# A change to a kernel

A Trainium2 kernel in raw Bass. Each change is traced through the code before it is run; then its result is given, and at the end why.

## The inputs

From the reference program:

~~~python
D_MODEL = 1024
BATCH = 1
SEQ = 2048
DEPTH = 1
DEC_BATCH = 8
DEC_SEQ = 16
PAST_LEN = 512
CHUNK = 64
D_MIX = D_MODEL
D_A = D_MIX // 2
G_A = 4
C_A = D_A // G_A
GMLP_BLOCK = 128
D_B = D_MIX - D_A
H_B = 4
DK = D_B // H_B
DV = DK
CONV_W = 4
D_QKV = 3 * D_B
DN_CHUNK = 64
D_FF = -(-8 * D_MODEL // (3 * 256)) * 256
D_IN = 2 * D_A + 4 * D_B + 2 * H_B
EPS = 1e-6
kernel_name = "hymba_gmlp_gated_deltanet_stream_step"
_drawn_inputs = setup_inputs
def setup_inputs(seed: int = 0) -> dict:
    key = jax.random.key(seed)
    ks = jax.random.split(key, 24)
    def nrm(k, shape, s):
        return jax.random.normal(k, shape, jnp.float32) * s
    dt = jnp.exp(jax.random.uniform(ks[7], (DEPTH, H_B), jnp.float32, math.log(1e-3), math.log(1e-1)))
    return {
        "x_prompt": nrm(ks[0], (BATCH, SEQ, D_MODEL), 1.0),
        "x_sample": nrm(ks[1], (DEC_BATCH, DEC_SEQ, D_MODEL), 1.0),
        "state_gdn": nrm(ks[2], (DEPTH, DEC_BATCH, H_B, DK, DV), 0.3),
        "state_conv": nrm(ks[3], (DEPTH, DEC_BATCH, CONV_W - 1, D_QKV), 1.0),
        "w_in": nrm(ks[4], (DEPTH, D_MODEL, D_IN), D_MODEL ** -0.5),
        "conv_w": nrm(ks[5], (DEPTH, CONV_W, D_QKV), CONV_W ** -0.5),
        "a_log": jnp.log(jax.random.uniform(ks[6], (DEPTH, H_B), jnp.float32, 1.0, 16.0)),
        "dt_bias": dt + jnp.log(-jnp.expm1(-dt)),
        "gdn_norm": 1.0 + nrm(ks[8], (DEPTH, DV), 0.05),
        "gmlp_ws": nrm(ks[9], (DEPTH, G_A, GMLP_BLOCK, GMLP_BLOCK), GMLP_BLOCK ** -0.5),
        "gmlp_bs": 1.0 + nrm(ks[10], (DEPTH, G_A, GMLP_BLOCK), 0.05),
        "gmlp_norm": 1.0 + nrm(ks[11], (DEPTH, D_A), 0.05),
        "w_o": nrm(ks[12], (DEPTH, D_MIX, D_MODEL), D_MIX ** -0.5),
        "norm1": 1.0 + nrm(ks[13], (DEPTH, D_MODEL), 0.05),
        "norm2": 1.0 + nrm(ks[14], (DEPTH, D_MODEL), 0.05),
        "w_gate": nrm(ks[15], (DEPTH, D_MODEL, D_FF), D_MODEL ** -0.5),
        "w_up": nrm(ks[16], (DEPTH, D_MODEL, D_FF), D_MODEL ** -0.5),
        "w_down": nrm(ks[17], (DEPTH, D_FF, D_MODEL), D_FF ** -0.5),
        "final_norm": 1.0 + nrm(ks[18], (D_MODEL,), 0.05),
    }
def setup_inputs(seed=0):
    import zlib
    import numpy as np
    out = dict(_drawn_inputs(seed))
    spreads = {}
    factors = {'gdn_norm': 3.014, 'gmlp_bs': 3.867}
    for name, (base, spread) in spreads.items():
        noise = np.random.default_rng([zlib.crc32(name.encode()), seed]).standard_normal(out[name].shape)
        drawn = base * np.exp(spread * noise) if base else spread * noise
        out[name] = __import__('jax').numpy.asarray(drawn.astype(out[name].dtype))
    for name, factor in factors.items():
        out[name] = (out[name] * factor).astype(out[name].dtype)
    return out
~~~

## The kernel

This version passes the check below. Parts that the changes do not touch are left out, as marked.

~~~python
import math
from contextlib import ExitStack
import concourse.bass as bass
from concourse import mybir
P = 128
D_MODEL = 1024
SEQ = 2048
DEC_BATCH, DEC_SEQ = 8, 16
CHUNK = 64
D_A = 512
G_A = 4
C_A = D_A // G_A
# ... lines 13 to 17 left out
LEVELS = 7
LV_P = 6
# ... lines 20 to 25 left out
GROUP = 6
# ... lines 27 to 32 left out
def mix_setup(nc, ctx):
    def sb(name, shape, dt=F32):
        return ctx.enter_context(nc.sbuf_tensor(name, shape, dt))
    return dict(
        ident=sb("ident", [P, P]),
        ones=sb("ones", [P, P]),
        upto=sb("upto", [P, P]),
        after=sb("after", [P, P]),
        link=sb("link", [P, LEVELS, P]),
# ... lines 42 to 45 left out
        neg_a=sb("neg_a", [P, H_B]),
# ... lines 47 to 49 left out
def stream_columns():
    names = [("k", 2 * D_A + D_B), ("q", 2 * D_A), ("v", 2 * D_A + 2 * D_B), ("va", D_A), ("u", 0), ("z", 2 * D_A + 3 * D_B)]
    return {(x, c): col + c * P for x, col in names for c in range(4)}
STREAMS = [(x, c) for x in ("k", "q", "v", "va", "u", "z") for c in range(4)]
ORDER = [("k", 0), ("ba", 0), ("k", 1), ("u", 0), ("k", 2), ("u", 1), ("k", 3), ("va", 0), ("q", 0), ("u", 2), ("q", 1),
         ("va", 1), ("q", 2), ("va", 2), ("q", 3), ("va", 3), ("v", 0), ("v", 1), ("v", 2), ("v", 3), ("u", 3),
         ("z", 0), ("z", 1), ("z", 2), ("z", 3)]
# ... lines 57 to 62 stand in the diff
    KC = D_MODEL // P
    flat = region[:].rearrange("p c n -> p (c n)")
    taken, views = 0, {}
    for name, shape, axes in (
            ("hraw", (KC, MACRO * P), "p (a b) -> p a b"),
# ... lines 68 to 83 left out
        if axes:
            view = view.rearrange(axes, **dict(zip("abcd", shape)))
        views[name] = view
        taken += n
# ... lines 88 to 94 stand in the diff
    ya_bias ya x0 xT0 x1 xT1 ya_out x2 xT2 rest_T dm0 dm1 s0 dm2 o_norm y s1 dm3 s2 s3""".split()
SAMPLE_POOL = "ident ws_zeroed masks lx_zeroed lt0 lt1 lt2".split()
# ... lines 97 to 116 left out
def prompt_phase(nc, sh, region, a, a_s):
    TILES = a["x"].shape[0]
# ... lines 119 to 121 left out
    MACROS = TILES // MACRO
    LV = LV_P
    SMALL = 4
    NI = len(ORDER)
    SLOT = NI
    ITEMS = MACROS * NI
    DONE = TILES - MACRO
    ALL = ITEMS + 2 * DONE
# ... lines 130 to 145 left out
        last = max(i for i in range(NI) if ORDER[i][0] in names and kind(i) == what)
        return 16 * sum(1 for i in range(j * NI + last + 1) if kind(i) == what and nth(i) % 2 == ring)
    with nc.cleanup_on_exit(), ExitStack() as ctx:
# ... lines 149 to 152 left out
        with nc.sbuf_tensor("early", [P, early_columns()], F32) as early:
            first = early_buffers(early)
        bufs = prompt_buffers(region)
        hraw, wraw, cin, conv, plain, ba, xf, h = (
            bufs[x] for x in ("hraw", "wraw", "cin", "conv", "plain", "ba", "xf", "h"))
        rc, yT, lt, LXs, kq_eb, v_rows, k_dec = (bufs[x] for x in ("rc", "yT", "lt", "LX", "kq_eb", "v_rows", "k_dec"))
# ... lines 159 to 163 left out
        ba = ba[:, 0]
        rows_of = [xf, conv.rearrange("p a b -> p (a b)")]
        ssum = sb("ssum", [P, 1])
        rstd = sb("rstd", [P, 1])
        halo = sb("halo", [P, 12, CONV_W - 1])
        z = sb("z", [P, H_B, P])
        va = sb("va", [P, G_A, P])
# ... lines 171 to 174 left out
        gates = sb("gates", [P, 2, 2, MACRO, H_B])
        g_upto = sb("g_upto", [P, 2, H_B, P], F32R)
        decay = sb("decay", [P, H_B, P])
        eb = sb("eb", [P, H_B, P])
# ... lines 179 to 182 left out
        mt = sb("mt", [P, H_B, P])
# ... lines 184 to 186 left out
        LX = [LXs[:, l] for l in range(LV)]
        S = sb("S", [P, H_B, P])
# ... lines 189 to 193 left out
        sq_q = sb("sq_q", [P, H_B, P])
# ... lines 195 to 198 left out
        wsT = sb("wsT", [P, G_A, P])
# ... lines 200 to 218 left out
        xf_s, h_s, conv_in, rows_in, conv_s, cin_s, tails, hT_s = (
            first[x] for x in ("xf", "h", "conv_in", "rows_in", "conv", "cin", "tails", "hT"))
        rows_at = [xf, plain.rearrange("p a b -> p (a b)"), squares, cin.rearrange("p a b -> p (a b)")[:, 0:D_MODEL]]
        h_of = [h, xf_s, h_s, h]
# ... lines 223 to 229 left out
        a_log = sb("a_log", [P, H_B])
# ... lines 231 to 236 left out
        pr = [bank("pr0"), bank("pr1")]
        gb = [bank(f"gb{i}") for i in range(5)]
        gs = bank("gs")
        heads = [x[:].rearrange("p (h i) -> p h i", h=H_B) for x in gb]
# ... lines 241 to 247 stand in the diff
            x_loaded squared ln_x rstd_ready h_ready h_turned hraw_ready hT_hi_ready hT_lo_ready
            w_hi_ready w_lo_ready item_done h_used kept halo_in tapped halo_out plain_ready ba_ready
            ba_turned eb_raw xa_ready nax_ready ex_ready lnx_ready b1_ready beta_ready sp_ready g_ready g_split g_rest
            small_pe gates_ready g_upto_ready
            silu_ready z_ready u_ready va_turned va_ready
            decay_pe eb_pe decay_exp eb_ready decay_ready kq_eb_ready
            k_turned ssk_ready ln_k inv_k_ready root_k_ready beta_n_ready
# ... lines 255 to 272 left out
        sample_x_loaded, sample_set_loaded, sample_ws_loaded, sample_bs_loaded, states_in = (
# ... lines 274 to 277 left out
        sample_pe, sample_act, sample_dve, sample_pool = (
            sem(x) for x in ("sample_pe", "sample_act", "sample_dve", "sample_pool"))
        def counts(names):
            return {x: i + 1 for i, x in enumerate(names)}
        pe_of, act_of, dve_of, pool_of = (counts(x) for x in (SAMPLE_PE, SAMPLE_ACT, SAMPLE_DVE, SAMPLE_POOL))
# ... lines 283 to 289 left out
        def sample_left(eng):
            eng.wait_ge(sample_pe, pe_of["s3"])
            eng.wait_ge(sample_act, act_of["r_o"])
            eng.wait_ge(sample_dve, dve_of["s3"])
            eng.wait_ge(s["lx_zeroed"], 1)
            eng.wait_ge(va_stored, 16)
            eng.wait_ge(tails_stored, 16)
            eng.wait_ge(states_stored, 16 * H_B)
            eng.wait_ge(sample_y_stored, 16)
        def past(eng, semaphore, count):
            if count > 0:
                eng.wait_ge(semaphore, count)
        def levels(t, l):
            return t * LV + l + 1
# ... lines 304 to 307 left out
        def over_heads(mask):
            return mask.rearrange("p (a i) -> p a i", a=1).to_broadcast([P, H_B, P])
# ... lines 310 to 313 left out
            def upto(t, stop):
                while done[0] < (t + MACRO) * SLOT + stop:
                    sample_step(done[0])
                    quarter(done[0] // 4, done[0] % 4)
                    done[0] += 1
# ... lines 319 to 323 left out
        def _(sp):
# ... lines 325 to 379 left out
            def quarter(n, part):
# ... lines 381 to 389 left out
                if part == 1 and ITEMS + DONE + 3 <= n < ALL + 3:
                    store_h2(1, n - 3)
                if part == 3 and ITEMS + DONE + 2 <= n < ALL + 2:
                    store_h2(0, n - 2)
                if part == 3:
                    if 1 <= n <= ITEMS and kind(n - 1) == "plain":
# ... lines 396 to 402 stand in the diff
                    sp.wait_ge(sample_act, act_of["tails2"])
                    sp.dma_start(a_s["new_conv"], tail_rows).then_inc(tails_stored, 16)
                if i in STATES_AT:
                    h_ = STATES_AT.index(i)
                    sp.wait_ge(sample_dve, dve_of[f"s{h_}"])
                    sp.dma_start(a_s["new_gdn"][:, h_].rearrange("b k v -> k b v"), S_s[:, h_]).then_inc(states_stored, 16)
                if i == 55:
                    sp.wait_ge(sample_dve, dve_of["y"])
                    sp.dma_start(a_s["y"][0], yT.rearrange("p c i -> p (c i)")).then_inc(sample_y_stored, 16)
            upto = paced(quarter, sample_step)
            def load_x(m):
                sp.wait_ge(s["h_ready"], m)
# ... lines 415 to 515 left out
        def _(pool):
# ... lines 517 to 556 left out
            pool.wait_ge(sample_pe, pe_of["u"])
            pool.memset(LXs[:, 0:LV_S], 0.0).then_inc(sample_pool, now("lx_zeroed"))
            pool.wait_ge(tails_stored, 16)
            for l in range(LV_S):
                pool.wait_ge(sample_dve, dve_of["mt"])
                if l >= 2:
                    pool.wait_ge(sample_pe, pe_of[f"lx{l - 2}"])
                pool.tensor_tensor(lt[:, l % 2], mt[:], over_heads(sh["link"][:, l + 1, :]), ALU.mult)\
                    .then_inc(sample_pool, now(f"lt{l}"))
# ... lines 566 to 578 stand in the diff
                act.preload_act_table_set("natural_log_exp_and_others")
            def split_weights(n):
                if n < ALL:
                    act.wait_ge(raw_loaded[n % 2], 16 * (n // 2 + 1))
                    past(act, s["item_done"], n - RING_W + 1)
# ... lines 584 to 590 stand in the diff
                    past(act, s["h_used"], 3 * (j - 1) + part + 1)
                else:
                    past(act, s["item_done"], FRESH[j])
                for k in (2 * part, 2 * part + 1):
                    act.activation(hT_hi[:, k], hraw[:, k], ACT.Copy).then_inc(s["hT_hi_ready"], 1)
            def keep_item(n):
                act.wait_ge(s["item_done"], n + 1)
                ring = nth(n) % 2
                if kind(n) == "conv":
                    past(act, s["tapped"], CONV_W * (nth(n) - 1))
                    past(act, s["halo_out"], nth(n) - 1)
                    act.activation(cin[:, ring, CONV_W - 1:CONV_W - 1 + NT], pr[n % 2][:], ACT.Copy).then_inc(s["kept"], 1)
                elif kind(n) == "ba":
                    past(act, s["ba_turned"], n // NI)
                    act.activation(ba, pr[n % 2][:], ACT.Copy).then_inc(s["ba_ready"], 1)
                else:
# ... lines 607 to 627 stand in the diff
                act.wait_ge(sample_act, act_of["squared"])
# ... lines 629 to 634 stand in the diff
                act.wait_ge(sample_dve, dve_of["cin" if j < 2 else "bs"])
                for c in range(4):
                    last = act.activation(cin_s[:, 4 * j + c, :, CONV_W - 1:],
                                          pr[j % 2][:, c * P:(c + 1) * P].rearrange("p (b r) -> p b r", b=B_S), ACT.Copy)
# ... lines 639 to 641 left out
                if j < 2:
                    act.wait_ge(sample_act, act_of[f"silu_{x}"])
                    act.activation(sq[j][:], act3[j][:], ACT.Square).then_inc(sample_act, now(f"sq_{x}"))
            def sample_values():
                act.wait_ge(sample_pe, pe_of["va"])
                act.activation(va[:].rearrange("p g i -> p (g i)"), pr[1][:], ACT.Gelu_apprx_tanh)\
                   .then_inc(sample_act, now("va"))
            def sample_tails():
                act.wait_ge(sample_pe, pe_of["tails"])
                for j in range(3):
                    act.activation(tail_rows[:, j * D_B:(j + 1) * D_B], tail_banks[j][0:B_S * (CONV_W - 1), :], ACT.Copy)\
                       .then_inc(sample_act, now(f"tails{j}"))
# ... lines 654 to 659 stand in the diff
                act.wait_ge(sample_pe, pe_of[product])
                act.activation(dst, src, ACT.Ln, bias=sh["eps"][:], scale=scale).then_inc(sample_act, now(ln))
                act.wait_ge(sample_act, act_of[ln])
                if bias is None:
                    act.activation(dst, dst, ACT.Exp, scale=-0.5).then_inc(sample_act, now(to))
                else:
                    act.activation(dst, dst, ACT.Exp, scale=-0.5, bias=bias).then_inc(sample_act, now(to))
            def sample_level(l):
                act.wait_ge(sample_pe, pe_of[f"lx{l}"])
# ... lines 669 to 675 stand in the diff
                    act.wait_ge(sample_dve, dve_of["nax"])
                    act.activation(small_s[:, 3, :], small_s[:, 2, :], ACT.Exp).then_inc(sample_act, now("ex"))
                    act.wait_ge(sample_act, act_of["ex"])
                    act.activation(small_s[:, 4, :], small_s[:, 3, :], ACT.Ln, bias=1.0).then_inc(sample_act, now("lnx"))
                if i == 5:
                    act.wait_ge(sample_pe, pe_of["decay"])
                    act.activation(decay[:], heads[0], ACT.Exp).then_inc(sample_act, now("decay"))
                    act.wait_ge(sample_pe, pe_of["eb"])
                    act.activation(eb[:], heads[1], ACT.Exp).then_inc(sample_act, now("eb"))
                    act.wait_ge(sample_pe, pe_of["gates"])
                    act.activation(gates_s[:], gb[4][:, 0:gates_s.shape[1]], ACT.Exp).then_inc(sample_act, now("gates"))
# ... lines 687 to 744 left out
            def gates_of(j):
                act.wait_ge(s["small_pe"], j + 1)
                past(act, s["s_ready"], MACRO * (j - 1))
                act.activation(gates[:, j % 2], gs_small, ACT.Exp).then_inc(s["gates_ready"], 1)
# ... lines 749 to 810 left out
            def output_squares(t):
                act.wait_ge(s["o_pe"], t + 1)
                act.wait_ge(s["x_new"], (t + 1) * (LV - 1))
                act.wait_ge(s["lx_pe"], levels(t, LV - 1))
# ... lines 815 to 818 left out
            def slot(t):
# ... lines 820 to 825 left out
                    query_squares(t)
# ... lines 827 to 840 stand in the diff
                            gmlp_squares(t)
# ... lines 842 to 857 left out
                if t >= 0:
# ... lines 859 to 871 stand in the diff
                if m == 1:
# ... lines 873 to 885 stand in the diff
        @block.vector
        def _(dve):
            def split_weights(n):
                if n < ALL:
# ... lines 890 to 892 left out
            def split_h(j, part):
                for k in (2 * part, 2 * part + 1):
                    dve.wait_ge(s["hT_hi_ready"], j * KC + k + 1)
                    dve.tensor_tensor(hT_lo[:, k], hraw[:, k], hT_hi[:, k].bitcast(F32), ALU.subtract)\
                       .then_inc(s["hT_lo_ready"], 1)
            def conv_halo(n):
# ... lines 899 to 906 left out
                dve.tensor_copy(own, cin[:, ring, NT:NT + CONV_W - 1]).then_inc(s["halo_out"], 1)
            def conv_tap(n, i):
# ... lines 909 to 912 left out
                src = cin[:, ring, i:i + NT]
# ... lines 914 to 917 left out
                else:
                    dve.wait_ge(s["tapped"], CONV_W * m + i)
# ... lines 920 to 925 stand in the diff
                    split_h(FRESH.index(n), 3)
                if part == 1:
                    split_weights(n + 2)
                if part == 3:
                    if 1 <= n <= ITEMS and kind(n - 1) == "conv":
                        conv_halo(n - 1)
# ... lines 932 to 939 stand in the diff
                    scale_rows(TILES + nth(n - 2), rows_of[nth(n - 2) % 2])
                if part == 2 and ITEMS + DONE + 2 <= n < ALL + 2:
                    h2_columns(0, nth(n - 2))
            def add_item(n):
                m, ring = nth(n), nth(n) % 2
                dve.wait_ge(s["item_done"], n + 1)
                if kind(n) == "first":
                    dve.wait_ge(half_loaded[ring], 16 * (m // 2 + 1))
                    dve.tensor_tensor(plain[:, ring], pr[n % 2][:], plain[:, ring], ALU.add).then_inc(s["first_added"], 1)
                else:
                    dve.wait_ge(row_loaded[ring], 32 * (m // 2 + 1))
                    own = rows_of[ring][:, HC:]
                    dve.tensor_tensor(own, pr[n % 2][:], own, ALU.add).then_inc(s["second_added"], 1)
# ... lines 953 to 967 left out
                dve.tensor_scalar(sh["neg_a"][:], sh["neg_a"][:], -1.0, None, ALU.mult).then_inc(sample_dve, now("neg_a"))
# ... lines 969 to 986 left out
                dve.tensor_copy(wsT_s[:], heads[0]).then_inc(sample_dve, now("wsT"))
# ... lines 988 to 1024 left out
                dve.tensor_tensor(g_s[:], small_s[:, 6, :], sh["neg_a"][:], ALU.mult).then_inc(sample_dve, now("g"))
# ... lines 1026 to 1040 left out
                dve.tensor_tensor(decay[:], decay[:], over_heads(upto_s[:]), ALU.mult).then_inc(sample_dve, now("decay"))
# ... lines 1042 to 1057 left out
                dve.scalar_tensor_tensor(out=XT[:], in0=mt[:], scalar=-1.0, in1=over_heads(sh["link"][:, 0, :]),
                                         op0=ALU.mult, op1=ALU.mult).then_inc(sample_dve, now("xt_neg"))
                dve.wait_ge(sample_dve, dve_of["xt_neg"])
                dve.tensor_tensor(XT[:], XT[:], over_heads(sh["ident"][:]), ALU.add).then_inc(sample_dve, now("xt"))
# ... lines 1062 to 1077 left out
            def of_streams(h_):
                dve.wait_ge(sample_act, act_of["delta"])
                if h_ >= 2:
                    dve.wait_ge(sample_pe, pe_of[f"s{h_ - 2}"])
                elif h_ == 1:
                    dve.wait_ge(sample_pe, pe_of["rest_turned"])
                else:
                    dve.wait_ge(sample_pe, pe_of["lx2"])
# ... lines 1086 to 1088 left out
            def sample_state(h_):
                dve.wait_ge(sample_pe, pe_of[f"s{h_}"])
                for b in range(B_S):
                    c = 2 * H_B + h_ * B_S + b
                    last = dve.scalar_tensor_tensor(out=S_s[:, h_, b], in0=S_s[:, h_, b], scalar=gates_s[:, c:c + 1],
# ... lines 1094 to 1100 stand in the diff
                    sample_keys()
                if i == 10:
                    sample_products()
                if i == 14:
                    dve.wait_ge(sample_pe, pe_of["sa"])
                    dve.tensor_tensor(ya[:], heads[3], bs_s[:], ALU.add).then_inc(sample_dve, now("ya_bias"))
                    dve.wait_ge(sample_dve, dve_of["ya_bias"])
                    dve.wait_ge(sample_act, act_of["u"])
# ... lines 1109 to 1154 left out
            def scale_rows(m, rows):
                dve.wait_ge(s["rstd_ready"], m + 1)
                if m >= TILES:
                    dve.wait_ge(s["h_turned"], 2 * m)
                if m == MACRO - 1:
                    dve.wait_ge(s["h_turned"], 2)
                to = h_of[m] if m < MACRO else h[:]
                dve.tensor_scalar(to, rows[:], rstd[:, 0:1], None, ALU.mult).then_inc(s["h_ready"], 1)
# ... lines 1163 to 1169 stand in the diff
                return x.rearrange("p (a h) -> p a h", a=1).to_broadcast([P, MACRO, H_B])
            def gates_raw(j):
                dve.wait_ge(s["eb_raw"], j + 1)
                dve.tensor_tensor(small[:, 1], gs_cols[:, :, P - 4:], per_tile(sh["dt_bias"][:]), ALU.add)\
                   .then_inc(s["xa_ready"], 1)
                dve.wait_ge(s["xa_ready"], j + 1)
# ... lines 1176 to 1185 left out
                dve.tensor_tensor(g[:], small[:, 6], per_tile(sh["neg_a"][:]), ALU.mult).then_inc(s["g_ready"], 1)
# ... lines 1187 to 1197 left out
                    last = dve.tensor_tensor(g_upto[:, i], over_heads(sh["upto"][:]), wide, ALU.mult)
# ... lines 1199 to 1201 left out
                dve.tensor_tensor(decay[:], decay[:], over_heads(sh["upto"][:]), ALU.mult).then_inc(s["decay_ready"], 1)
# ... lines 1203 to 1210 left out
            def products(t):
# ... lines 1212 to 1221 left out
                last.then_inc(s["mt_ready"], 1)
                dve.wait_ge(s["mt_ready"], t + 1)
                dve.scalar_tensor_tensor(out=XT[:], in0=mt[:], scalar=-1.0, in1=over_heads(sh["link"][:, 0, :]),
                                         op0=ALU.mult, op1=ALU.mult).then_inc(s["xt_neg"], 1)
                dve.wait_ge(s["xt_neg"], t + 1)
                dve.tensor_tensor(XT[:], XT[:], over_heads(sh["ident"][:]), ALU.add).then_inc(s["xt_ready"], 1)
# ... lines 1228 to 1233 stand in the diff
                dve.tensor_tensor(attn[:], heads[3], decay[:], ALU.mult).then_inc(s["attn_ready"], 1)
            def decayed_keys(t):
                dve.wait_ge(s["ssk_ready"], (t + 1) * H_B)
                dve.wait_ge(s["gates_ready"], t // MACRO + 1)
# ... lines 1238 to 1242 left out
            def level(l, t):
                if l < LV - 1:
                    dve.wait_ge(s["xlx_pe"], t * (LV - 1) + l + 1)
                    if l == 0:
                        dve.wait_ge(s["x_ready"], t + 1)
                    else:
                        dve.wait_ge(s["x_new"], t * (LV - 1) + l)
                    even = halves(X[:], l, 0)
                    dve.tensor_tensor(even, even, half_bank(gb[1], l), ALU.subtract).then_inc(s["x_new"], 1)
# ... lines 1252 to 1257 stand in the diff
                odd = halves(XT[:], l, 1)
                dve.tensor_tensor(odd, odd, half_bank(gb[2], l), ALU.subtract).then_inc(s["xT_new"], 1)
# ... lines 1260 to 1300 left out
            def slot(t):
                j = (t + MACRO) // MACRO
                if t >= 0:
# ... lines 1304 to 1306 left out
                    products(t)
# ... lines 1308 to 1313 stand in the diff
                if fronted(t) is not None:
                    upto(t, 9)
                    scale_rows(fronted(t), xf)
# ... lines 1317 to 1346 left out
            dve.wait_ge(sample_act, act_of["raw_v"])
            dve.tensor_copy(tails.rearrange("p c (b r) -> p c b r", b=B_S), cin_s[:, :, :, C_S:])\
               .then_inc(sample_dve, now("tails"))
# ... lines 1350 to 1358 stand in the diff
            h_columns(0, 2)
# ... lines 1360 to 1369 left out
        def _(pe):
# ... lines 1371 to 1374 left out
            def quarter(n, part):
                if part == 2 and ITEMS + DONE + 2 <= n < ALL + 2:
                    turn_h2(0, nth(n - 2))
                if part == 0 and ITEMS + DONE + 3 <= n < ALL + 3:
                    turn_h2(1, nth(n - 3))
                if n >= ALL:
                    return
                if part == 0:
                    pe.wait_ge(s["w_lo_ready"], n + 1)
# ... lines 1384 to 1390 stand in the diff
                        pe.wait_ge(s[what], nth(n - 2) + 1)
                w = n % RING_W
                for k in (2 * part, 2 * part + 1):
                    if n in FRESH:
                        pe.wait_ge(s["hT_lo_ready"], KC * FRESH.index(n) + k + 1)
                    last = three(pr[n % 2][:], w_hi[:, w, k], w_lo[:, w, k], hT_hi[:, k], hT_lo[:, k],
# ... lines 1397 to 1415 left out
            def sample_block(x, c):
                to = {"q": pr[0], "k": pr[1], "v": pr[0], "z": gb[3], "u": gb[4]}[x]
# ... lines 1418 to 1428 left out
            def sample_masks():
# ... lines 1430 to 1437 left out
                last.then_inc(sample_pe, now("ws_p"))
            def sample_values():
                pe.wait_ge(w_cut[CUT_OF["va"]], 16)
                for k in range(KC):
                    last = pe.matmul(pr[1][:], hT_s[:, k], w_s[CUT_OF["va"]][:, k], start=(k == 0), stop=(k == KC - 1))
                last.then_inc(sample_pe, now("va"))
            def sample_gates():
                pe.wait_ge(sample_dve, dve_of["cin"])
                for k in range(KC):
                    last = pe.matmul(ba_s, hT_s[:, k], w_s[CUT_OF["z"]][:, k, D_B:D_B + 2 * H_B],
                                     start=(k == 0), stop=(k == KC - 1))
# ... lines 1449 to 1457 stand in the diff
                last.then_inc(sample_pe, now("tails"))
            def sample_level_lx(l):
                pe.wait_ge(sample_pool, pool_of[f"lt{l}"])
                pe.wait_ge(sample_dve, dve_of[f"x{l - 1}" if l else "x"])
                for h_ in range(H_B):
                    last = pe.matmul(of_head(gb[0], h_), lt[:, l % 2, h_], halves(X[:, h_:h_ + 1], l, 0),
                                     start=True, stop=True)
                last.then_inc(sample_pe, now(f"lx{l}"))
            def sample_level_xlx(l):
                pe.wait_ge(sample_act, act_of[f"lx{l}"])
# ... lines 1468 to 1472 left out
            def sample_state(h_):
# ... lines 1474 to 1476 left out
                for i in range(2):
# ... lines 1478 to 1488 stand in the diff
                    over_partitions(gb[1][:], "ones_r", g_upto[:, 0], g_upto[:, 1]).then_inc(sample_pe, now("eb"))
                    for i_, mask in enumerate((after_s, sh["ones"])):
                        pe.matmul(gb[4][:, i_ * H_B:(i_ + 1) * H_B], mask[:], g_s[:], start=True, stop=True)
                    pe.matmul(gb[4][:, 2 * H_B:2 * H_B + H_B * B_S], sh["ones"][:], g_of[:].rearrange("p h b -> p (h b)"),
                              start=True, stop=True).then_inc(sample_pe, now("gates"))
                    pe.matmul(gb[3][:], sh["ones"][:], flat(sq[1][:]), start=True, stop=True).then_inc(sample_pe, now("ssk"))
                    pe.matmul(gb[2][:], sh["ones"][:], flat(sq[0][:]), start=True, stop=True).then_inc(sample_pe, now("ssq"))
                if i == 9:
                    pe.wait_ge(sample_dve, dve_of["k_eb"])
                    pe.wait_ge(sample_act, act_of["eb"])
# ... lines 1499 to 1567 left out
            def turn_h2(i, m):
                pe.wait_ge(s["h_ready"], TILES + m + 1)
                pe.wait_ge(s["va_ready"], turned["va"])
                past(pe, s["h2_ready"], turned["h2"])
                for k in range(4 * i, 4 * i + 4):
                    last = pe.transpose(gs[:, (k % 4) * P:(k % 4 + 1) * P], h[:, k * P:(k + 1) * P], sh["ident"][:])
                last.then_inc(s["h_turned"], 1)
                turned["h2"] += 1
            def turn_h(i, m):
                if i == 0:
# ... lines 1578 to 1591 stand in the diff
                past(pe, s["va_ready"], MACRO * (j - 1) + 2)
                for i in range(MACRO):
                    last = pe.transpose(gs[:, i * P:(i + 1) * P], ba[:, i * P:(i + 1) * P], sh["ident"][:])
# ... lines 1595 to 1600 stand in the diff
                last.then_inc(s["small_pe"], 1)
            def turn_va(t):
                pe.wait_ge(rc_loaded[t % 2], 16 * (t // 2 + 1))
                m = min(t + 2 * MACRO, TILES)
                pe.wait_ge(s["hraw_ready"], 2 * m)
                pe.wait_ge(s["gates_ready"], min((t + 6) // MACRO, MACROS))
# ... lines 1607 to 1706 left out
            def output_norm(t):
                pe.wait_ge(s["ln_a"], t + 1)
                pe.wait_ge(s["sq_sum_ready"], t + 1)
                pe.matmul(gb[4][:], sh["ones"][:], flat(sq_o[:]), start=True, stop=True).then_inc(s["sso_pe"], 1)
            def slot(t):
# ... lines 1712 to 1718 left out
                    keys_queries(t)
                    upto(t, 8)
# ... lines 1721 to 1731 stand in the diff
                            keys_state(t)
                    upto(t, 10 + 2 * l)
# ... lines 1734 to 1760 left out
            pe.wait_ge(sample_act, act_of["raw_q"])
            sample_columns("v")
            pe.wait_ge(sample_act, act_of["raw_k"])
# ... lines 1764 to 1785 stand in the diff
def out_buffers(region):
# ... lines 1787 to 1819 left out
def out_phase(nc, bufs, x_tiles, mixed, done, w_o, norm2_row, w_gate, w_up, w_down, final_norm, y_tiles):
    TILES = len(x_tiles)
# ... lines 1822 to 1831 left out
    with nc.cleanup_on_exit(), ExitStack() as ctx:
# ... lines 1833 to 1837 left out
        wraw, wdraw, gate_act, act, fnorm, ident = (bufs[x] for x in ("wraw", "wdraw", "gate_act", "act", "fnorm", "ident"))
# ... lines 1839 to 1851 left out
        rstd = sb("rstd", [P, GROUP])
# ... lines 1853 to 1870 left out
        squared = sem("squared_b")
# ... lines 1872 to 1978 left out
        def _(act_e):
# ... lines 1980 to 2000 left out
            def exp_and_ln():
                act_e.preload_act_table_set("natural_log_exp_and_others")
# ... lines 2003 to 2186 left out
            def past(semaphore, count):
                if not (isinstance(count, int) and count == 0):
                    pe.wait_ge(semaphore, count)
# ... lines 2190 to 2330 left out
~~~

## The check

Each version is built for the chip and then run in the instruction-level simulator with its race detector on. The run must end, and the outputs must be finite and agree with the reference within bounds. A version can fail by a data race, a semaphore race, a deadlock, NaN or inf, wrong values, a read of memory that it has not written, or a refusal by the build. The simulator fills memory that was never written with NaN and refuses most reads of bytes that still belong to an earlier tile.

## Change 1, to the kernel above

~~~diff
--- before.py
+++ after.py
@@ -57,6 +57,7 @@
 MACRO = 4
 EARLY = 20
 RING_W = 3
+SAMPLE_FROM = 2
 STATES_AT = [42, 46, 50, 54]
 TAIL_AT = 12 * D_MODEL + 8 + 2 * EARLY * P
 def prompt_buffers(region):
@@ -88,7 +89,7 @@
     return views
 SAMPLE_PE = """rows cin h0 h1 q ws ws_p k v va z ba u tails decay eb gates ssk ssq k_turned kk qk sa
     lx0 xlx0 lx1 ssa xlx1 lx2 xlx2 ks_qs rest_turned delta o s0 sso s1 s2 s3""".split()
-SAMPLE_ACT = """a squared ln_x rstd raw_q silu_q sq_q raw_k silu_k sq_k raw_v silu_v va tails0 tails1 tails2 z u
+SAMPLE_ACT = """squared ln_x rstd a raw_q silu_q sq_q raw_k silu_k sq_k raw_v silu_v z va u tails0 tails1 tails2
     eb_raw ex lnx decay eb gates ln_k r_k ln_q r_q lx0 sq_a lx1 ln_a r_a lx2 v_rows delta sq_o ln_o r_o""".split()
 SAMPLE_DVE = """cols cin neg_a h hT0 hT1 masks_r bs wsT q0 q1 q2 q3 k0 k1 k2 k3 v0 v1 v2 v3 tails
     xa nax b1 beta sp g g_split g_rest g_upto g_of decay kn qn q_dec k_eb mt xt_neg xt x attn k_dec
@@ -241,7 +242,7 @@
         ks_qs = [gb[i][:].rearrange("p (h a i) -> p h a i", a=2, i=P) for i in (2, 3)]
         ba_s = gb[2][:, 0:2 * H_B]
         o_views = [(slice(2 * i, 2 * i + 2), x[:, :, 1]) for i, x in enumerate(ks_qs)]
-        tail_banks = [gb[0], gb[1], pr[1]]
+        tail_banks = [gb[0], gb[1], gs]
         gs_cols = gs[:].rearrange("p (t c) -> p t c", t=MACRO)
         gs_small = gs[:, 0:2 * MACRO * H_B].rearrange("p (a t h) -> p a t h", a=2, t=MACRO)
         names = """ahead_loaded set_loaded set_masks ws_turned ws_copied ws_ready masks_r
@@ -396,7 +397,8 @@
                         store_stream(n - 1)
                     if 2 <= n <= ITEMS + 1 and kind(n - 2) == "conv":
                         store_stream(n - 2)
-            def sample_step(i):
+            def sample_step(quarter_no):
+                i = quarter_no - SAMPLE_FROM
                 if i == 1:
                     sp.wait_ge(sample_act, act_of["va"])
                     sp.dma_start(a_s["new_v"], va[:].rearrange("p g i -> p (g i)")).then_inc(va_stored, 16)
@@ -566,13 +568,6 @@
             pool.wait_ge(sample_pe, pe_of["s3"])
             pool.memset(S[:], 0.0)
             pool.memset(LXs[:, LV_S:], 0.0).then_inc(s["lx_zeroed"], 1)
-            sample_left(pool)
-            for t in range(TILES):
-                for l in range(LV):
-                    pool.wait_ge(s["mt_ready"], t + 1)
-                    past(pool, s["lx_pe"], levels(t, l - 2))
-                    pool.tensor_tensor(lt[:, l % 2], mt[:], over_heads(sh["link"][:, l + 1, :]), ALU.mult)\
-                        .then_inc(s["lt_ready"], 1)
         @block.scalar
         def _(act):
             def exp_and_ln():
@@ -584,7 +579,7 @@
                     act.activation(w_hi[:, n % RING_W], wraw[:, n % 2], ACT.Copy).then_inc(s["w_hi_ready"], 1)
             def split_h(j, part):
                 if j < MACROS:
-                    act.wait_ge(s["hraw_ready"], 2 * MACRO * (j + 1))
+                    act.wait_ge(s["hraw_ready"], 2 * MACRO * (j + 1) - (1 if part < 2 else 0))
                 else:
                     act.wait_ge(s["wo_loaded"], 16 * (j - MACROS + 1))
                 if part < 3:
@@ -607,21 +602,19 @@
                     past(act, plain_stored[ring], 16 * (nth(n) // 2))
                     act.activation(plain[:, ring], pr[n % 2][:], ACT.Copy).then_inc(s["plain_ready"], 1)
             def quarter(n, part):
+                if part == 0 and 1 <= n <= ITEMS:
+                    keep_item(n - 1)
                 if part > 0 and n + 1 in FRESH:
                     split_h(FRESH.index(n + 1), part - 1)
                 if part == 0 and n in FRESH[1:]:
                     split_h(FRESH.index(n), 3)
                 if part == 1:
                     split_weights(n + 2)
-                if part == 2 and 1 <= n <= ITEMS:
-                    keep_item(n - 1)
                 if part == 3 and ITEMS + DONE < n <= ALL:
                     act.wait_ge(s["second_added"], nth(n - 1) + 1)
                     front(TILES + nth(n - 1), rows_of[nth(n - 1) % 2])
             now = steps_of(SAMPLE_ACT)
             def sample_front():
-                act.wait_ge(sample_set_loaded, 16 * 8)
-                act.activation(sh["neg_a"][:], a_log[:], ACT.Exp).then_inc(sample_act, now("a"))
                 act.wait_ge(sample_pool, pool_of["ident"])
                 act.wait_ge(sample_x_loaded, 16)
                 act.activation(h_s, xf_s, ACT.Square, accum_out=ssum[:]).then_inc(sample_act, now("squared"))
@@ -629,6 +622,8 @@
                 act.activation(rstd[:], ssum[:], ACT.Ln, bias=sh["eps"][:], scale=1.0 / D_MODEL).then_inc(sample_act, now("ln_x"))
                 act.wait_ge(sample_act, act_of["ln_x"])
                 act.activation(rstd[:], rstd[:], ACT.Exp, scale=-0.5).then_inc(sample_act, now("rstd"))
+                act.wait_ge(sample_set_loaded, 16 * 8)
+                act.activation(sh["neg_a"][:], a_log[:], ACT.Exp).then_inc(sample_act, now("a"))
             def sample_stream(j):
                 x = "qkv"[j]
                 act.wait_ge(sample_pe, pe_of[x])
@@ -654,6 +649,7 @@
             def sample_gates():
                 act.wait_ge(sample_pe, pe_of["z"])
                 act.activation(z[:], heads[3], ACT.Silu).then_inc(sample_act, now("z"))
+                sample_values()
                 act.wait_ge(sample_pe, pe_of["u"])
                 act.activation(u_s[:], heads[4], ACT.Gelu_apprx_tanh).then_inc(sample_act, now("u"))
             def sample_rsqrt(dst, src, product, ln, to, scale, bias=None):
@@ -669,7 +665,8 @@
                 if l == 0:
                     act.wait_ge(sample_pool, pool_of["lx_zeroed"])
                 act.activation(halves(LX[l], l, 0), half_bank(gb[0], l), ACT.Copy).then_inc(sample_act, now(f"lx{l}"))
-            def sample_step(i):
+            def sample_step(quarter_no):
+                i = quarter_no - SAMPLE_FROM
                 if i == 0:
                     act.wait_ge(sample_pe, pe_of["ba"])
                     act.activation(small_s[:, 0, :], ba_s[:, 0:H_B], ACT.Exp, scale=-1.0).then_inc(sample_act, now("eb_raw"))
@@ -827,14 +824,17 @@
                 if (t + MACRO) % MACRO == 1 and j < MACROS:
                     upto(t, 8)
                     gates_raw(j)
-                    upto(t, 9)
-                    gates_of(j)
                 if fronted(t) is not None:
                     upto(t, 9)
                     front(fronted(t), xf)
+                if t < 0 and (t + MACRO) % MACRO == 1 and j < MACROS:
+                    upto(t, 18)
+                    gates_of(j)
                 if t >= 0:
                     for l in range(LV):
                         upto(t, 10 + 2 * l)
+                        if l == 4 and (t + MACRO) % MACRO == 1 and j < MACROS:
+                            gates_of(j)
                         level(l, t)
                         upto(t, 11 + 2 * l)
                         if l == 1:
@@ -859,13 +859,13 @@
                     silu_z(t)
                 if 0 <= t + 1 < TILES:
                     if t + 1 < DONE:
-                        upto(t + 1, 1)
+                        upto(t + 1, 3)
                     gelu_streams(t + 1)
                     exp_and_ln()
+            exp_and_ln()
             sample_front()
             for j in range(3):
                 sample_stream(j)
-            sample_values()
             exp_and_ln()
             for m in range(MACRO):
                 front(m, rows_at[m], conv_in[:, 0:D_MODEL])
@@ -873,13 +873,13 @@
                     split_weights(0)
                 if m == 2:
                     split_weights(1)
-            sample_tails()
+            act.wait_ge(sample_pe, pe_of["u"])
+            for part in range(4):
+                split_h(0, part)
             act.preload_act_table_set("silu_and_others")
             sample_gates()
             exp_and_ln()
-            act.wait_ge(sample_pe, pe_of["tails"])
-            for part in range(4):
-                split_h(0, part)
+            sample_tails()
             for t in range(-MACRO, TILES):
                 slot(t)
             upto(TILES - 1, SLOT + 12)
@@ -920,6 +920,8 @@
                     dve.scalar_tensor_tensor(out=conv[:, ring], in0=src, scalar=w, in1=conv[:, ring], op0=ALU.mult,
                                              op1=ALU.add).then_inc(s["tapped"], 1)
             def quarter(n, part):
+                if part == 0 and ITEMS < n <= ALL:
+                    add_item(n - 1)
                 if part > 0 and n + 1 in FRESH:
                     split_h(FRESH.index(n + 1), part - 1)
                 if part == 0 and n in FRESH[1:]:
@@ -932,8 +934,6 @@
                         conv_tap(n - 1, 0)
                 elif 2 <= n <= ITEMS + 1 and kind(n - 2) == "conv":
                     conv_tap(n - 2, part + 1)
-                if part == 2 and ITEMS < n <= ALL:
-                    add_item(n - 1)
                 if part == 0 and ITEMS + DONE + 3 <= n < ALL + 3:
                     h2_columns(1, nth(n - 3))
                 if part == 1 and ITEMS + DONE + 2 <= n < ALL + 2:
@@ -1094,7 +1094,8 @@
                                                     in1=gb[b // 4][:, (b % 4) * P:(b % 4 + 1) * P],
                                                     op0=ALU.mult, op1=ALU.add)
                 last.then_inc(sample_dve, now(f"s{h_}"))
-            def sample_step(i):
+            def sample_step(quarter_no):
+                i = quarter_no - SAMPLE_FROM
                 if i == 1:
                     sample_gates()
                 if i == 7:
@@ -1163,7 +1164,8 @@
             def h_columns(i, m):
                 dve.wait_ge(s["h_turned"], 2 * m + i + 1)
                 past(dve, s["hT_lo_ready"], KC * (m // MACRO))
-                dve.tensor_tensor(hraw[:, 4 * i:4 * i + 4, (m % MACRO) * P:(m % MACRO + 1) * P], gs_cols,
+                turned_rows = heads[0] if i == 1 and m < MACRO else gs_cols
+                dve.tensor_tensor(hraw[:, 4 * i:4 * i + 4, (m % MACRO) * P:(m % MACRO + 1) * P], turned_rows,
                                   sh["cols"][:, 4 * i:4 * i + 4].rearrange("p (c a) -> p c a", a=1)
                                   .to_broadcast([P, 4, P]), ALU.mult).then_inc(s["hraw_ready"], 1)
             def per_tile(x):
@@ -1228,6 +1230,11 @@
                 dve.wait_ge(s["xt_ready"], t + 1)
                 past(dve, s["sso_pe"], t)
                 dve.transpose(flat(X[:]), flat(XT[:])).then_inc(s["x_ready"], 1)
+                masked_rows(0, t)
+            def masked_rows(l, t):
+                past(dve, s["lx_pe"], levels(t, l - 2))
+                dve.tensor_tensor(lt[:, l % 2], mt[:], over_heads(sh["link"][:, l + 1, :]), ALU.mult)\
+                   .then_inc(s["lt_ready"], 1)
             def attention(t):
                 dve.wait_ge(s["qk_pe"], t + 1)
                 past(dve, s["o_pe"], t)
@@ -1252,6 +1259,8 @@
                 if l < SMALL:
                     dve.wait_ge(s["x_new"], t * (LV - 1) + l + 1)
                     dve.transpose(flat(XT[:]), flat(X[:])).then_inc(s["xT_new"], 1)
+                    if l + 2 < LV:
+                        masked_rows(l + 2, t)
                     return
                 dve.wait_ge(s["xlxT_pe"], t * (LV - SMALL) + l - SMALL + 1)
                 dve.wait_ge(s["xT_new"], levels(t, l - 1))
@@ -1308,6 +1317,7 @@
                     upto(t, 7)
                     attention(t)
                     decayed_keys(t)
+                    masked_rows(1, t)
                 if (t + MACRO) % MACRO == 1 and j < MACROS:
                     upto(t, 8)
                     gates_raw(j)
@@ -1350,9 +1360,9 @@
             scale_rows(0, rows_at[0])
             scale_rows(1, rows_at[1])
             h_columns(0, 0)
-            scale_rows(2, rows_at[2])
             h_columns(1, 0)
             split_weights(0)
+            scale_rows(2, rows_at[2])
             h_columns(0, 1)
             h_columns(1, 1)
             scale_rows(3, rows_at[3])
@@ -1384,7 +1394,7 @@
                     if n == 0:
                         pe.wait_ge(sample_act, act_of["raw_v"])
                     if n == 1:
-                        pe.wait_ge(sample_act, act_of["tails2"])
+                        pe.wait_ge(sample_act, act_of["va"])
                     if n >= 2:
                         what = {"conv": "kept", "ba": "ba_ready", "plain": "plain_ready", "first": "first_added",
                                 "second": "second_added"}[kind(n - 2)]
@@ -1449,9 +1459,8 @@
                 last.then_inc(sample_pe, now("ba"))
             def sample_tails():
                 pe.wait_ge(sample_dve, dve_of["tails"])
-                pe.wait_ge(sample_dve, dve_of["wsT"])
                 pe.wait_ge(s["ws_copied"], 1)
-                pe.wait_ge(sample_act, act_of["va"])
+                pe.wait_ge(s["hraw_ready"], 2 * MACRO)
                 for c in range(12):
                     last = pe.transpose(tail_banks[c // 4][0:B_S * (CONV_W - 1), (c % 4) * P:(c % 4 + 1) * P], tails[:, c],
                                         sh["ident"][:])
@@ -1478,11 +1487,11 @@
                     last = pe.matmul(gb[i][:], k_dec[:, h_], dm[h_ % 2][:, 4 * i:4 * i + 4].rearrange("p b i -> p (b i)"),
                                      start=True, stop=True)
                 last.then_inc(sample_pe, now(f"s{h_}"))
-            def sample_step(i):
+            def sample_step(quarter_no):
+                i = quarter_no - SAMPLE_FROM
                 if i == 4:
                     pe.wait_ge(sample_dve, dve_of["g_of"])
-                    pe.wait_ge(sample_act, act_of["tails1"])
-                    pe.wait_ge(sample_act, act_of["u"])
+                    pe.wait_ge(sample_act, act_of["tails2"])
                     pe.matmul(gb[0][:], after_r_s[:], flat(g_upto[:, 0]), start=True, stop=False)
                     pe.matmul(gb[0][:], after_r_s[:], flat(g_upto[:, 1]), start=False, stop=True)\
                       .then_inc(sample_pe, now("decay"))
@@ -1578,14 +1587,25 @@
                     pe.wait_ge(s["h_ready"], m + 1)
                     past(pe, s["hraw_ready"], 2 * m)
                     past(pe, s["va_ready"], m - 2 * MACRO + 1)
-                    if m >= MACRO:
-                        past(pe, s["gates_ready"], min((m - MACRO + 3) // MACRO, MACROS))
+                    if m % MACRO == 1 and m > MACRO:
+                        pe.wait_ge(s["xa_ready"], m // MACRO)
+                        pe.wait_ge(s["eb_raw"], m // MACRO)
+                    elif m > MACRO:
+                        pe.wait_ge(s["gates_ready"], min((m - 1) // MACRO, MACROS))
                 else:
                     pe.wait_ge(s["hraw_ready"], 2 * m + 1)
-                rows = h_of[m] if m < MACRO else h
                 for k in range(4 * i, 4 * i + 4):
-                    last = pe.transpose(gs[:, (k % 4) * P:(k % 4 + 1) * P], rows[:, k * P:(k + 1) * P], sh["ident"][:])
+                    last = pe.transpose(gs[:, (k % 4) * P:(k % 4 + 1) * P], h[:, k * P:(k + 1) * P], sh["ident"][:])
                 last.then_inc(s["h_turned"], 1)
+            def turn_first(m):
+                pe.wait_ge(s["h_ready"], m + 1)
+                for i, to in enumerate((gs, gb[0])):
+                    if i == 1 and m == 0:
+                        pe.wait_ge(sample_dve, dve_of["wsT"])
+                    past(pe, s["hraw_ready"], 2 * m - 1 + i if m > 0 else 0)
+                    for k in range(4 * i, 4 * i + 4):
+                        last = pe.transpose(to[:, (k % 4) * P:(k % 4 + 1) * P], h_of[m][:, k * P:(k + 1) * P], sh["ident"][:])
+                    last.then_inc(s["h_turned"], 1)
             def turn_gates(j):
                 pe.wait_ge(s["ba_ready"], j + 1)
                 past(pe, s["hraw_ready"], 2 * (MACRO * (j + 1) + 1) if j + 1 < MACROS else 2 * TILES)
@@ -1595,6 +1615,7 @@
                 last.then_inc(s["ba_turned"], 1)
             def sum_gates(j):
                 pe.wait_ge(s["g_ready"], j + 1)
+                pe.wait_ge(s["hraw_ready"], 2 * min(MACRO * (j + 1) + 2, TILES))
                 for i, mask in enumerate((sh["after"], sh["ones"])):
                     last = pe.matmul(gs[:, i * MACRO * H_B:(i + 1) * MACRO * H_B], mask[:],
                                      g[:].rearrange("p t h -> p (t h)"), start=True, stop=True)
@@ -1721,11 +1742,10 @@
                 if (t + MACRO) % MACRO == 1 and j < MACROS:
                     upto(t, 6)
                     turn_gates(j)
-                upto(t, 9)
-                if (t + MACRO) % MACRO == 1 and j < MACROS:
-                    sum_gates(j)
                 for l in range(LV):
                     upto(t, 9 + 2 * l)
+                    if l == 4 and (t + MACRO) % MACRO == 1 and j < MACROS:
+                        sum_gates(j)
                     if t >= 0:
                         level_lx(l, t)
                         if l == 0:
@@ -1764,22 +1784,18 @@
             sample_values()
             sample_block("z", 0)
             sample_block("z", 1)
-            turn_h(0, 0)
+            turn_first(0)
             sample_block("z", 2)
-            turn_h(1, 0)
             sample_block("z", 3)
             sample_gates()
-            turn_h(0, 1)
+            turn_first(1)
             sample_block("u", 0)
-            turn_h(1, 1)
+            turn_first(2)
             sample_block("u", 1)
-            turn_h(0, 2)
+            turn_first(3)
             sample_block("u", 2)
-            turn_h(1, 2)
             sample_block("u", 3)
             sample_tails()
-            turn_h(0, 3)
-            turn_h(1, 3)
             for t in range(-MACRO, TILES):
                 slot(t)
             upto(TILES - 1, SLOT + 12)
~~~

### Trace

1. Hunks in order.
   - `SAMPLE_FROM = 2` is added. `SAMPLE_ACT` puts `a` after `rstd`, `z va u` next, and the tails last.
   - `tail_banks[2]` goes from `pr[1]` to `gs`. The SP, ACT, DVE and PE `sample_step` are shifted by 2.
   - Pool loses the prompt `lt` loop and its `sample_left`. DVE gains `masked_rows`.
   - ACT: `split_h` threshold 2*MACRO*(j+1) - 1 for parts 0 and 1; `keep_item` at part 0; `sample_front`, `sample_values`, `sample_tails` and `split_h(0)` reordered; `gates_of` later; the pace before `gelu_streams` is 3.
   - DVE: `add_item` at part 0; `h_columns` reads `heads[0]` for i=1, m<4; `scale_rows(2)` later.
   - PE: n==1 waits on `va`; tails waits changed; step 4 waits on `tails2`; `turn_h` waits split; `turn_first` added; `sum_gates` at l==4.

2. ACT counts. Emission is squared, ln_x, rstd, a, the streams, then `z`, `va`, `u`, then tails0..2. This equals the new list. `neg_a` on DVE needs `a`, now number 4, which needs only x, ident and the loaded set. No wait cycle appears.

3. Does `lt` on DVE keep its slots? LV=6.
   - Slot t issues 0 in `products`, 1 after `decayed_keys`, then l+2 in `level(l)` for l=0..3, giving 2,3,4,5. That is six `lt_ready` increments in the old order.
   - At t=0 the guards for 0 and 1 are -1 and 0, so none. At t=5, l=0 waits for `lx_pe` 29 (level 4 of tile 4, same slot 0) and l=1 waits for 30. l=5 waits for `levels(t,3)`, the previous user of slot 1.
   - `mt` is read after `products` waited on `mt_ready`. At l=3, `masked_rows(5)` needs `level_lx(3)`, which needs the earlier `lt` 3 and `x_new`. No cycle.

4. What went with pool's `sample_left`? It kept pool off `lt` and `mt` before the sample finished. Pool's last sample read of `mt` precedes its own wait on `s3` and the `lx_zeroed` increment. Whether DVE calls `sample_left` before t=0 is in omitted lines; its earlier write of prompt `mt` needed the same guard.

5. `turn_first`, m=0.
   - gs is written and `h_turned` is 1. gb[0] then waits for `wsT`, the DVE copy out of `heads[0]`; `h_turned` becomes 2.
   - m=1: gs waits for `hraw_ready` 1, gb[0] waits for 2. m=3: 5 and 6.
   - `h_columns(i,m)` waits 2m+i+1 and reads the matching bank. `gs_cols` and `heads[0]` are both [P,4,P]. Row buffer `h` is reused at m=3 behind `h_turned` 2. The bank handoffs close.

6. DVE order: scale 0, scale 1, both columns of tile 0, split 0, scale 2. ACT runs front 0 and 1 and splits weights 0 before needing scale 2, so `split_weights(0)` does not wait on a later DVE instruction.

7. Tails. gb[0] and gs are free at `hraw_ready` 8, and gb[1] keeps `ws_copied`. The dropped `wsT` wait already occurred in `turn_first(0)`. The dropped `va` wait guarded pr[1], no longer a target; item 1 now waits for `va` before pr[1].
   - Who protects gs afterwards? `turn_h(0,4)` waits for `h_ready` 5, which needs DVE, which needs `front(4)` on ACT, behind `sample_tails` in the queue. The Trainium skill states ScalarE is strict FIFO, and the later increment follows the gs read.
   - gb[0] in sample step 4 waits for `tails2`, whose number is above `u` and `z`, so gb[4] and gb[3] are covered too.

8. `split_h` with 7: `hraw_ready` runs (m,0),(m,1). Count 7 is tile 3 with i=0, so chunks 0..3 are complete. Parts 0 and 1 read k=0..3; parts 2 and 3 wait for 8. For j=1 it is 15 and 16. Right.
   - `split_h(0)` now follows only PE `u`, while PE still reads `tails` from `early`. Whether `hT_hi` shares those bytes is in omitted allocation lines. `u` is after every sample weight matmul, so weights and `hT_s` are finished. The tails overlap stays open.

9. gs around gates. At t=-3, `turn_gates(0)` waits for `hraw_ready` 10. `turn_h(0,5)` has m%4==1, so it waits for `xa_ready` 1 and `eb_raw` 1, the DVE and ACT reads of the turned gates. `sum_gates(0)` waits for 12, both halves of tile 5. m=6 waits for `gates_ready` 1. At t=9, j=3, the count is 2*min(18,16)=32, the last tile.
   - Could `sum_gates` wait on a later `turn_h`? That would need tile t+8 turned after l=4, and `turn_va(2)` would also have to follow slot 1's l=4. Both call sites are omitted, while ACT's `gelu_streams(t+1)` sits after the level loop, which fits.
   - `gates_of` on ACT is at pace 18 against PE 17. `g_ready` is made from pace 8. `gates[:, j%2]` keeps its `s_ready` guard.

10. Pacing. `keep_item(n-1)` at index 4n needs PE through 4n-1, and PE needs it only at 4(n+1), so no cycle. The DVE side is tighter: for `v2`, ring reuse needs the taps of `v0`, which end at 4n-2.
    - With `upto(t+1, 3)` and t+1=3 the base is 175. Index 176 is n=44 and needs DVE through 174, the last quarter of slot 2. DVE must reach it before a wait on ACT's slot 3. The start of DVE's slot is omitted, and no printed line contradicts it.

11. `add_item` at part 0 needs `item_done` n and rows whose ring predecessor, item n-3, is scaled in quarter n-1. PE wants `first_added` at the next part 0. This closes as far as shown.

12. Shift by 2. All four engines shift alike. Negative i matches no printed branch. The last step, 75, lands on quarter 77, below 100 where t=0 starts, so every sample step is still issued.

13. Forecast: no printed line leads to a failure. The riskiest new access is the tails transpose into gs and its reuse by `turn_h(0,4)`, closed by `pe.wait_ge(s["h_ready"], m + 1)` through ACT's FIFO. What remains is the unseen `hT_hi` placement (race) and the pace of step 10 (deadlock). A pass is expected.

Verdict before the run: it passes the check (chance of passing: 73 in 100).

### Result

The version failed with a data race.

~~~text
RaceCondition: Single-core race (core 0)
WRITE(hT_lo_p) without proper synchronization with prior op READ(early) which is PE instruction #238, but this WRITE is only synchronized with PE instructions through #237.
Prior Instruction I-7176 :  PE Matmult wait:S[hraw_ready_p]>=8 out=[dt.float32@gb0_p_set:[[512, 24], [1, 128]]] in=[dt.float32@ident_set:[[128, 128], [1, 128]], dt.float32@early_set+6048:[[7360, 128], [1, 24]]] start_tensor_calc=True stop_tensor_calc=True is_transpose=True tile_size=(128, 32) tile_position=(0, 0) 
Current Instruction I-3638 : DVE TensorTensor wait:S[hT_hi_ready_p]>=4 out=[dt.float32r@hT_lo_p_set+1536:[[4096, 128], [1, 512]]] in=[dt.float32@w_in_sb_set+1536:[[24640, 128], [1, 512]], dt.float32@hT_hi_p_set+1536:[[4096, 128], [1, 512]]] op=AluOpType.subtract  update:S[hT_lo_ready_p]++1
~~~

## Trying a fix

Step 8 left this overlap open: PE #238, the first `tails` transpose, reads `early` from 6048, while DVE writes `hT_lo` from 1536, ordered only through PE #237. The repair puts `pe_of["tails"]` before `split_h(0)`; the ACT wait covers both split outputs.

~~~diff
--- before.py
+++ after.py
@@ -874,5 +874,5 @@
                 if m == 2:
                     split_weights(1)
-            act.wait_ge(sample_pe, pe_of["u"])
+            act.wait_ge(sample_pe, pe_of["tails"])
             for part in range(4):
                 split_h(0, part)
~~~

`hT_hi` now follows the last tails transpose, and DVE's `hT_lo` follows `hT_hi_ready`, so the reported pair is ordered. PE's tails wait for `hraw_ready` 8, which DVE supplied before its first split already when ACT required 8; none of PE's printed tails waits needs the later ACT gates. The new wait should therefore not close a cycle. A hidden pacing deadlock or later race in the moved gate code remains the main risk. Chance of passing: 82 in 100.

The patched version passed the check.

The run confirms that the restored wait cures the fault; the patched version was not run on a chip. `split_h(0)` still precedes `sample_gates()`, but it gives up its overlap with the tail transposes. A `tails` wait in DVE's `split_h` would be another place, if `hT_hi` shares none of their bytes. That no cycle closes rested partly on left-out lines: DVE's order before its first split and what raises `ws_copied`. The run ended, which bears this out.

## Why change 1 failed

The deciding rule comes from the message: a write must be ordered after an earlier read of the same bytes. Before the change, ACT's `act.wait_ge(sample_pe, pe_of["tails"])` ahead of the first split supplied that order for ACT; DVE had it already from `h_turned` 8, since PE ran `turn_h(0, 3)` and `turn_h(1, 3)` behind `sample_tails()`, and the change put `turn_first(3)` ahead of the tails. The call `sample_tails()`, which waits for the same count, also stood ahead of the splits; the change moved it behind them, so neither wait was left in front. The Trainium skill's page "Trainium Architecture — The Big Picture" calls unsynchronised access by independent engines a real hazard, so a chip could transpose overwritten tails and store a wrong `new_conv`. How often is not run.

The trace in hindsight. Step 8 came to the right place and left it: "The tails overlap stays open." It asked about `hT_hi` and called the placement a matter of omitted allocation lines. The one-line scope of `early`, followed by `bufs = prompt_buffers(region)` and the further allocations, was printed and shows that its bytes may be reused. Step 1 recorded only a reordering and did not list the lost wait for `tails`, which the passing kernel had directly before the `split_h(0, part)` loop, nor that moving `sample_tails()` took its wait away from in front of the splits.

Step 7 discussed which banks the tail transposes write, but not how long their source in `early` must live. Step 8 also looked only at ACT's writes, while the reported write is DVE's to `hT_lo`.

Step 13 is false where it says that "no printed line leads to a failure": the lost wait for `tails` does. It named the transpose into `gs` as the riskiest access, kept only the placement of `hT_hi` as a residual race and forecast a pass, although step 8 had found no line that closes the overlap. The patched version puts back that one wait and passes.

To carry over. When a change replaces a wait on one count with a wait on an earlier count, list every read between the two counts and check whether its source buffer was already released for reuse by the writes behind the wait, including writes on another engine that inherit that order.
